# A change to a kernel

A Trainium2 kernel in Tile for eight cores. Each change is traced through the code before it is run; then its result is given, and at the end why.

## The inputs

From the reference program:

~~~python
D_MODEL = 1024
BATCH = 1
SEQ = 256
DEPTH = 2
N_MIXERS = 2
N_POOL_LAYERS = (DEPTH + 1) // 2
N_DN_LAYERS = DEPTH // 2
RMS_EPS = 1e-6
POOL_WINDOWS = (2, 4, 8, 16)
POOL_GROUPS = len(POOL_WINDOWS)
POOL_GROUP_DIM = D_MODEL // POOL_GROUPS
DN_HEAD_DIM = 128
DN_HEADS = D_MODEL // DN_HEAD_DIM
DN_KEY_DIM = DN_HEADS * DN_HEAD_DIM
DN_CONV = 4
DN_CHUNK = 64
DN_IN_DIM = 4 * DN_KEY_DIM + 2 * DN_HEADS
DENSE_FF = 2816
N_EXPERTS = 8
TOP_K = 2
EXPERT_FF = 3584
kernel_name = "hybrid_pool_gdn_moe_trunk"
_drawn_inputs = setup_float32
def setup_float32(seed: int = 0) -> dict:
    key = jax.random.key(0)
    ks = jax.random.split(key, 24)
    f32 = jnp.float32
    D = D_MODEL
    NP, ND = N_POOL_LAYERS, N_DN_LAYERS
    def nrm(k, shape, fan_in):
        return jax.random.normal(k, shape, f32) * (fan_in ** -0.5)
    def gain(k, shape):
        return 1.0 + 0.05 * jax.random.normal(k, shape, f32)
    dt = jnp.exp(jax.random.uniform(ks[10], (ND, DN_HEADS), f32,
                                    minval=math.log(1e-3), maxval=math.log(1e-1)))
    return {
        "x": jax.random.normal(ks[0], (BATCH, SEQ, D), f32),
        "norm_mix_g": gain(ks[1], (DEPTH, D)),
        "norm_ffn_g": gain(ks[2], (DEPTH, D)),
        "pool_w_in": nrm(ks[3], (NP, D, D), D),
        "pool_w_group": nrm(ks[4], (NP, POOL_GROUPS, POOL_GROUP_DIM, POOL_GROUP_DIM), POOL_GROUP_DIM),
        "pool_scale": gain(ks[5], (NP, D)),
        "dn_w_in": nrm(ks[6], (ND, D, DN_IN_DIM), D),
        "dn_conv_w": nrm(ks[7], (ND, DN_CONV, 3 * DN_KEY_DIM), DN_CONV),
        "dn_a_log": jnp.log(jax.random.uniform(ks[8], (ND, DN_HEADS), f32, minval=1.0, maxval=16.0)),
        "dn_dt_bias": dt + jnp.log(-jnp.expm1(-dt)),
        "dn_norm_g": gain(ks[9], (ND, DN_HEAD_DIM)),
        "dn_w_out": nrm(ks[11], (ND, DN_KEY_DIM, D), DN_KEY_DIM),
        "ffn_w_gate": nrm(ks[12], (NP, D, DENSE_FF), D),
        "ffn_w_up": nrm(ks[13], (NP, D, DENSE_FF), D),
        "ffn_w_down": nrm(ks[14], (NP, DENSE_FF, D), DENSE_FF),
        "moe_router_w": nrm(ks[15], (ND, D, N_EXPERTS), D),
        "moe_router_b": 0.01 * jax.random.normal(ks[16], (ND, N_EXPERTS), f32),
        "moe_w_gate": nrm(ks[17], (ND, N_EXPERTS, D, EXPERT_FF), D),
        "moe_w_up": nrm(ks[18], (ND, N_EXPERTS, D, EXPERT_FF), D),
        "moe_w_down": nrm(ks[19], (ND, N_EXPERTS, EXPERT_FF, D), EXPERT_FF),
        "final_norm_g": gain(ks[20], (D,)),
    }
def setup_float32(seed=0):
    import zlib
    import numpy as np
    out = dict(_drawn_inputs(seed))
    spreads = {}
    factors = {'moe_router_b': 2.815}
    for name, (base, spread) in spreads.items():
        noise = np.random.default_rng([zlib.crc32(name.encode()), seed]).standard_normal(out[name].shape)
        drawn = base * np.exp(spread * noise) if base else spread * noise
        out[name] = __import__('jax').numpy.asarray(drawn.astype(out[name].dtype))
    for name, factor in factors.items():
        out[name] = (out[name] * factor).astype(out[name].dtype)
    return out
def setup_inputs():
    return {k: jnp.asarray(v).astype(jnp.bfloat16) for k, v in setup_float32(0).items()}
~~~

## The kernel

This version passes the check below. Parts that the changes do not touch are left out, as marked.

~~~python
import numpy as np
import ml_dtypes
import concourse.bass as bass
from concourse import mybir
ALL = ("core_a", "core_b", "hbm")
F32 = mybir.dt.float32
BF = mybir.dt.bfloat16
I32 = mybir.dt.int32
OP = mybir.AluOpType
AF = mybir.ActivationFunctionType
GROUPS = [list(range(8))]
EPS = 1e-6
def input_shard_spec():
    return {
        "pool_w_in": (None, None, ("core_a", "core_b")),
        "pool_w_group": (None, ("core_a", "core_b"), None, "hbm"),
        "pool_scale": (None, ALL),
        "dn_a_log": (None, ALL),
        "dn_dt_bias": (None, ALL),
        "dn_w_out": (None, None, ALL),
        "ffn_w_gate": (None, None, ALL),
        "ffn_w_up": (None, None, ALL),
# ... lines 23 to 27 left out
def _tables():
    bf = ml_dtypes.bfloat16
    i = np.arange(128)
    I, J = i[:, None], i[None, :]
    cols = {}
    parts = []
    at = 0
    def add(name, a):
        nonlocal at
        a = np.asarray(a, np.float32)
        assert a.shape[0] == 128
        cols[name] = (at, at + a.shape[1])
        at += a.shape[1]
        parts.append(a)
    def twice(a):
        return np.concatenate([a, a], 1)
    bd = I // 16 == J // 16
# ... lines 45 to 52 left out
    split = at
    add("ustrict", (I < J))
    add("iota", np.broadcast_to(J, (128, 128)))
    for tt in range(2):
        m = np.zeros((128, 32))
        for r in range(128):
            m[r, tt * 16 + r % 16] = 1
        add("sel%d" % tt, m)
    add("pair", (I % 32 == J % 32) & (I < 64) & (J < 64))
# ... lines 62 to 70 left out
    mlow = np.zeros((8, 8), np.float32)
# ... lines 72 to 76 left out
def kernel(tc, ins, outs):
    nc = tc.nc
    V, S, T, G = nc.vector, nc.scalar, nc.tensor, nc.gpsimd
    const_np, cols, band_np, mlow_np, wide_np, split = _tables()
    const_d = nc.inline_tensor(const_np, name="k_const")
    ident_d = nc.inline_tensor(np.eye(128).astype(ml_dtypes.bfloat16), name="k_ident")
    band_d = nc.inline_tensor(band_np, name="k_band")
    mlow_d = nc.inline_tensor(mlow_np, name="k_mlow")
    wide_d = nc.inline_tensor(wide_np, name="k_wide")
    pid = nc.partition_id()
    x, out = ins["x"], outs[0]
    persist = tc.alloc_tile_pool(name="persist", bufs=1)
    psum = tc.alloc_tile_pool(name="psum", bufs=1, space=bass.MemoryType.PSUM)
    def ptile(shape, dt=F32, tag="ps", bufs=8):
        return psum.tile(shape, dt, tag=tag, bufs=bufs, name="ps")
    last_w = [None]
    def link(d, dep, kind, why):
        tc.add_manual_dep(
            d.ins, dep.ins.name,
            mybir.DependencyInfo(kind, mybir.DependencyReason.DATA),
            reason=why,
        )
    since, tabled = [], [None]
    def act(*a, **kw):
        d = S.activation(*a, **kw)
        if tabled[0] is not None:
            link(d, tabled[0], mybir.DependencyClass.NoSync, "table")
        since.append(d)
        return d
    def table(name):
        p = S.preload_act_table_set(name)
        for d in since:
            link(p, d, mybir.DependencyClass.NoSync, "table")
        if tabled[0] is not None:
            link(p, tabled[0], mybir.DependencyClass.NoSync, "table")
        since.clear()
        tabled[0] = p
        return p
    def wload(out_, in_, dep=None):
        d = nc.sync.dma_start(out=out_, in_=in_)
        if dep is not None:
            link(d, dep, mybir.DependencyClass.Sync, "pace")
        if last_w[0] is not None:
            link(d, last_w[0], mybir.DependencyClass.NoSync, "order")
        last_w[0] = d
        return d
    ident = persist.tile([128, 128], BF, name="ident")
    ctab = persist.tile([128, const_np.shape[1] - split], BF, name="ctab")
    gains = persist.tile([128, 32], F32, name="gains")
    gate_w = [persist.tile([128, 8, 896], BF, name="gw%d" % i) for i in range(3)]
    up_w = [persist.tile([128, 8, 896], BF, name="uw%d" % i) for i in range(3)]
    hT = [persist.tile([128, 8, 256], BF, name="hT%d" % i, tag="hT", bufs=2) for i in range(2)]
    hown = persist.tile([128, 256], F32, name="hown")
    ones_1 = persist.tile([128, 128], BF, name="ones_1")
    ones8 = persist.tile([8, 128], F32, name="ones8")
    epsc = persist.tile([128, 1], F32, name="epsc")
    rc = persist.tile([128, 2], F32, name="rc")
    rows = []
    rw = persist.tile([128, 8, 8], BF, name="rw")
    rbias = persist.tile([128, 8], BF, name="rbias")
    mlow = persist.tile([128, 8], F32, name="mlow")
    def C(name):
        a, b = cols[name]
        return ctab[:, a - split : b - split] if a >= split else dtab[:, a:b]
    G.memset(epsc[:], EPS)
    G.memset(ones8[:], 1.0)
    early = tc.alloc_tile_pool(name="early", bufs=1, side="left")
    dn = tc.alloc_tile_pool(name="dn", bufs=1, side="right")
    rb = dn.tile([128, 256], F32, name="rb")
    lrow = dn.tile([128, 256], F32, name="lrow")
    lcol = dn.tile([128, 2], F32, name="lcol")
    sqo = dn.tile([128, 256], BF, name="sqo")
    dtab = dn.tile([128, split], BF, name="dtab")
    table("natural_log_exp_and_others")
    def warm(n, dep, w=256):
        p_ = ptile([128, 256])
        for _ in range(n):
            d = T.matmul(p_[:, 0:w], ones_1[:], wide1[:, 0:w], start=True, stop=True)
            if dep is not None:
                link(d, dep, mybir.DependencyClass.NoSync, "warm")
            dep = d
        return dep
    wide1 = dn.tile([128, 256], BF, name="wide1")
# ... lines 160 to 162 left out
    xs = early.tile([128, 2, 1024], BF, name="xs", tag="xs")
    grow = early.tile([32, 128], BF, name="grow")
    crow = early.tile([12, 128], BF, name="crow")
    xo = early.tile([128, 2, 128], BF, name="xo")
    pw = early.tile([128, 8, 256], BF, name="pw")
    band = early.tile([128, 2, 256], BF, name="band")
    pg = early.tile([128, 2, 128], BF, name="pg")
    scol = early.tile([128, 1], BF, name="scol")
    alog = dn.tile([128, 1], BF, name="alog")
    dtb = dn.tile([128, 1], BF, name="dtb")
    ng = dn.tile([128, 128], BF, name="ng")
    fgate = early.tile([128, 8, 352], BF, name="fgate")
    fup = early.tile([128, 8, 352], BF, name="fup")
    dwin = dn.tile([128, 8, 528], BF, name="dwin")
    dwout = dn.tile([128, 8, 128], BF, name="dwout")
# ... lines 178 to 190 left out
    ps = ptile([128, 32], BF)
# ... lines 192 to 194 left out
    gown = persist.tile([128, 3], F32, name="gown")
    for i, row in enumerate((16, 8, 24)):
        V.tensor_copy(gown[:, i : i + 1], gains[:, bass.ds(pid + row, 1)])
    ss0 = early.tile([128, 2], F32, name="ss0")
    r0 = early.tile([128, 2], F32, name="r0")
    junks = early.tile([128, 2, 1024], BF, name="junks", tag="facts")
    xgT = early.tile([128, 8, 256], BF, name="xgT")
    act(junks[:, 0, :], xs[:, 0, :], AF.Square, accum_out=ss0[:, 0:1])
    for k in range(8):
        ps = ptile([128, 256], BF)
        for tt in range(2):
# ... lines 206 to 213 left out
    u = early.tile([128, 2, 256], BF, name="u")
    for tt in range(2):
        ps = ptile([128, 256])
# ... lines 217 to 219 left out
    mT = early.tile([128, 2, 256], BF, name="mT")
    for j in range(2):
        ps = ptile([128, 256])
        for tt in range(2):
# ... lines 224 to 228 left out
    xoT = early.tile([128, 256], F32, name="xoT")
    ps = ptile([128, 256], BF)
    for tt in range(2):
        T.transpose(ps[:, tt * 128 : tt * 128 + 128], xo[:, tt, :], ident[:])
    act(xoT[:], ps[:], AF.Copy)
    scf = early.tile([128, 1], F32, name="scf")
    V.tensor_copy(scf[:], scol[:])
    ps = ptile([128, 256])
# ... lines 237 to 239 left out
    def share(i, dst, nwarm=0):
        rows.append(persist.tile([8, 256], F32, name="rows%d" % i, tag="rows", bufs=2))
        rown = persist.tile([1, 256], F32, name="rown%d" % i, tag="rown")
        hsend = persist.tile([128, 256], BF, name="hsend%d" % i, tag="hsend")
# ... lines 244 to 246 left out
        mm = T.matmul(p_[:], ones_1[:, 0:1], sqo[:], start=True, stop=True)
        if nwarm:
            warm(nwarm, mm)
        mark = act(rown[:], p_[:], AF.Copy)
        with tc.collective(replica_groups=GROUPS, shared_outs=[dst, rows[i][:]], sems=2) as cc:
            a = cc.remote_dma_broadcast_einops(dst, hsend[:], remote_sem=cc.sems[0], repeat="R p f -> S p R f")
            b = cc.remote_dma_broadcast_einops(rows[i][:], rown[:], remote_sem=cc.sems[1], repeat="R p f -> S (R p) f")
            cc.wait_inc(cc.sems[0], a, acquire=[dst])
            cc.wait_inc(cc.sems[1], b, acquire=[rows[i][:]])
        return mark
    def rms_row(i):
        p_ = ptile([128, 256])
        T.matmul(p_[:], ones8[:], rows[i][:], start=True, stop=True)
        act(lrow[:], p_[:], AF.Ln, scale=1.0 / 1024, bias=epsc[:])
        act(rb[:], lrow[:], AF.Exp, scale=-0.5)
    def rms_col(i, lc):
        p_ = ptile([128, 2])
        for tt in range(2):
            T.matmul(p_[:, tt : tt + 1], rows[i][:, tt * 128 : tt * 128 + 128], ones8[:, 0:1], start=True, stop=True)
        act(lc[:], p_[:], AF.Ln, scale=1.0 / 1024, bias=epsc[:])
        act(rc[:], lc[:], AF.Exp, scale=-0.5)
    mark = share(0, hT[0][:], 8)
    fdown = early.tile([128, 3, 8, 128], BF, name="fdown", tag="xs")
# ... lines 270 to 283 left out
    fact = early.tile([128, 3, 256], BF, name="fact")
    facts = early.tile([128, 3, 8, 256], BF, name="facts", tag="facts")
    rms_row(0)
    table("silu_and_others")
    with tc.collective(replica_groups=GROUPS, shared_outs=[facts[:]], sems=3) as cc:
        incs = []
        for m in range(3):
# ... lines 291 to 295 left out
            gu = early.tile([128, 2, 256], BF, name="gu", bufs=2)
            V.tensor_tensor(gu[0:n, 0], ps[0:n, 0], rb[0:n], OP.mult)
            V.tensor_tensor(gu[0:n, 1], ps[0:n, 1], rb[0:n], OP.mult)
            sg = early.tile([128, 256], BF, name="sg", bufs=2)
# ... lines 300 to 307 left out
        for m in range(3):
            n = min(128, 352 - 128 * m)
            cc.wait_inc(cc.sems[m], incs[m], acquire=[facts[0:n, m]])
    warm(6, mm)
    for s in (2, 3):
# ... lines 313 to 317 left out
    ps = ptile([128, 256])
# ... lines 319 to 323 left out
    mark = share(1, hT[1][:], 10)
    early.release()
    latel = tc.alloc_tile_pool(name="latel", bufs=1, side="left", reuse_waits="tile")
    gate_w.append(latel.tile([128, 8, 896], BF, name="gw3"))
    up_w.append(latel.tile([128, 8, 896], BF, name="uw3"))
# ... lines 329 to 331 left out
    down_w = [latel.tile([128, 28, 512], BF, name="dw0")]
    pending = []
    for i in range(4):
        for kk in range(4):
            for t_, d_ in ((gate_w[i], wg_d), (up_w[i], wu_d)):
                pending.append((t_[:, 2 * kk : 2 * kk + 2], d_[:, 2 * kk : 2 * kk + 2, 896 * i : 896 * i + 896]))
    for i in range(7):
        pending.append((down_w[0][:, 4 * i : 4 * i + 4], wd_d[:, 4 * i : 4 * i + 4, 0:512]))
    def pump(n, dep):
        for _ in range(min(n, len(pending))):
            o_, i_ = pending.pop(0)
            wload(o_, i_, dep)
            dep = None
    def idle(d):
        link(d, mark, mybir.DependencyClass.NoSync, "idle")
        return d
    dwab = dn.tile([128, 8, 2], BF, name="dwab")
    idle(V.tensor_copy(dwab[:, :, 0], dwin[:, :, bass.ds(pid + 520, 1)].rearrange("p a o -> p (a o)")))
    idle(V.tensor_scalar(dwab[:, :, 1], dwin[:, :, bass.ds(pid + 512, 1)].rearrange("p a o -> p (a o)"), -1.0, None, OP.mult))
    expa = dn.tile([128, 2], F32, name="expa")
    idle(act(expa[:, 0:1], alog[:], AF.Exp))
    idle(V.tensor_scalar(expa[:, 1:2], expa[:, 0:1], -1.0, None, OP.mult))
    dtb2 = dn.tile([128, 2], F32, name="dtb2")
    G.memset(dtb2[:], 0.0)
    idle(V.tensor_copy(dtb2[:, 0:1], dtb[:]))
    cwf = dn.tile([128, 12], F32, name="cwf")
    ps = ptile([128, 12], BF)
    T.transpose(ps[:], crow[:], ident[0:12, 0:12])
    idle(V.tensor_copy(cwf[:], ps[:]))
    dg = dn.tile([128, 12, 128], BF, name="dg")
    for i in (1, 4, 7, 10, 0, 3, 6, 9, 2, 5, 8, 11):
        idle(V.tensor_scalar(dg[:, i, :], ident[:], cwf[:, i : i + 1], None, OP.mult))
    uneg = dn.tile([128, 128], F32, name="uneg")
    idle(V.tensor_scalar(uneg[:], C("uincl"), expa[:, 1:2], None, OP.mult))
    aneg = dn.tile([128, 128], F32, name="aneg")
    idle(V.tensor_copy(aneg[:], expa[:, 1:2].broadcast_to([128, 128])))
    onesp = dn.tile([128, 2, 128], F32, name="onesp")
    G.memset(onesp[:, 0], 1.0)
    G.memset(onesp[:, 1], -1.0)
    spad = dn.tile([128, 3, 260], BF, name="spad")
# ... lines 372 to 374 left out
    wload(rw[:], ins["moe_router_w"][0].rearrange("(k p) c -> p k c", p=128))
    pump(21, None)
    h2 = hT[1]
    def flat(t):
        return t[:].rearrange("p a b -> p (a b)")
    def project(s):
        p_ = ptile([128, 256])
        for k in range(8):
            T.matmul(p_[:], dwin[:, k, s * 128 : s * 128 + 128], h2[:, k, :], start=k == 0, stop=k == 7)
        return p_
    psab = ptile([128, 2, 2])
    for tt in range(2):
# ... lines 387 to 393 left out
    xab = dn.tile([128, 2, 2], F32, name="xab")
    for tt in range(2):
        V.scalar_tensor_tensor(xab[:, tt, :], psab[:, tt, :], rc[:, tt : tt + 1], dtb2[:], OP.mult, OP.add)
    nab = dn.tile([128, 2, 2], F32, name="nab")
# ... lines 398 to 400 left out
    sp = dn.tile([128, 2, 2], F32, name="sp")
    V.scalar_tensor_tensor(sp[:], xab[:], 0.0, nab[:], OP.max, OP.add)
    V.tensor_tensor(spad[:, 0, 4:260], pq_[:], rb[:], OP.mult)
    act3 = dn.tile([128, 3, 256], BF, name="act3")
    def conv(s):
        p_ = ptile([128, 256])
        for j in range(4):
            T.matmul(p_[:], dg[:, j * 3 + s, :], spad[:, s, 1 + j : 257 + j], start=j == 0, stop=j == 3)
        return p_
    def sigm(src, shape):
        e = dn.tile([128, 256], F32, name="sge", tag="sge", bufs=3)
        e_ = e[:].rearrange("p (a b) -> p a b", a=2) if len(shape) == 3 else e[:]
        act(e_, src, AF.Exp, scale=-1.0)
        act(e[:], e[:], AF.Ln, bias=1.0)
        act(e[:], e[:], AF.Exp, scale=-1.0)
        return e
# ... lines 417 to 419 left out
    sqk = dn.tile([128, 2, 256], BF, name="sqk")
    V.tensor_tensor(sqk[:, 1, :], act3[:, 1, :], act3[:, 1, :], OP.mult)
    nsb = dn.tile([128, 2], F32, name="nsb")
    V.tensor_scalar(nsb[:], sp[:, :, 1], -1.0, None, OP.mult)
    a1 = dn.tile([128, 2, 128], F32, name="a1")
    a2 = dn.tile([128, 2, 128], F32, name="a2")
    for tt in range(2):
        V.tensor_scalar(a1[:, tt, :], uneg[:], sp[:, tt, 0:1], None, OP.mult)
    for tt in range(2):
# ... lines 429 to 432 left out
    gcs = dn.tile([128, 3], F32, name="gcs")
    V.tensor_copy(gcs[:], pgc[:, 0:3])
    ngc = dn.tile([128, 2], F32, name="ngc")
    V.tensor_scalar(ngc[:], pgc[:, 0:2], -1.0, None, OP.mult)
    alc = dn.tile([128, 2], F32, name="alc")
    V.tensor_tensor(alc[:], gcs[:, 0:2], nsb[:], OP.add)
    pv = project(2)
    V.tensor_tensor(spad[:, 2, 4:260], pv[:], rb[:], OP.mult)
    def both(m):
        return m.unsqueeze(1).broadcast_to([128, 2, 128])
    def coeff(name, ones, rhs, mask, bias):
        p_ = ptile([128, 2, 128])
        T.matmul(flat(p_), ones, flat(rhs), start=True, stop=False)
        T.matmul(flat(p_), ident[:], C(mask), start=False, stop=True)
        e_ = dn.tile([128, 2, 128], BF, name=name)
        for tt in range(2):
            act(e_[:, tt, :], p_[:, tt, :], AF.Exp, bias=bias[:, tt : tt + 1])
        return e_
    pkn = ptile([128, 256])
    T.matmul(pkn[:], ones_1[:], sqk[:, 1, :], start=True, stop=True)
    krow = dn.tile([128, 256], F32, name="krow", tag="sge", bufs=3)
    act(krow[:], pkn[:], AF.Ln, bias=epsc[:])
    act(krow[:], krow[:], AF.Exp, scale=-0.5)
    kn = dn.tile([128, 256], BF, name="kn")
    V.tensor_tensor(kn[:], act3[:, 1, :], krow[:], OP.mult)
    E = coeff("E", onesp[:, 1], a1, "nlow", alc)
    ET = coeff("ET", onesp[:, 0], a2, "nup", ngc)
    Eb = dn.tile([128, 2, 128], BF, name="Eb")
    ETb = dn.tile([128, 2, 128], BF, name="ETb")
# ... lines 462 to 464 left out
    for tt in range(2):
        c = slice(tt * 128, tt * 128 + 128)
        T.matmul(psg[:, tt, :], kn[:, c], kn[:, c], start=True, stop=True)
    def dtile(name, bufs=1, w=128):
        return dn.tile([128, 2, w], BF, name=name, tag=name, bufs=bufs)
    def evac(eng, dst, src, scale=1.0):
        if eng is S:
            act(dst, src, AF.Copy, scale=scale)
        else:
            V.tensor_copy(dst, src)
# ... lines 475 to 477 left out
    M = dtile("M")
    V.scalar_tensor_tensor(M[:], psg[:], -1.0, E[:], OP.mult, OP.mult)
    def square(Bx, Nx, both=True):
        pa = ptile([128, 2, 128])
        pb = ptile([128, 2, 128]) if both else None
        for tt in range(2):
            T.matmul(pa[:, tt, :], Nx[:, tt, :], Bx[:, tt, :], start=True, stop=True)
            if both:
                T.matmul(pb[:, tt, :], Bx[:, tt, :], Nx[:, tt, :], start=True, stop=True)
        return pa, pb
# ... lines 488 to 494 left out
    beta = dn.tile([128, 2], F32, name="beta")
    act(beta[:], nsb[:], AF.Exp)
    kds = dn.tile([128, 1], F32, name="kds")
    act(kds[:], ngc[:, 0:1], AF.Exp, bias=gcs[:, 2:3])
    bg1 = dn.tile([128, 1], F32, name="bg1")
    act(bg1[:], alc[:, 1:2], AF.Exp)
    pa, pb = square(B2, N2)
    px = ptile([128, 2, 128])
    for tt in range(2):
# ... lines 504 to 512 left out
    for tt in range(2):
        T.transpose(ptk[:, tt, :], kn[:, tt * 128 : tt * 128 + 128], ident[:])
    for tt in range(2):
        T.transpose(ptk[:, 2 + tt, :], act3[:, 2, tt * 128 : tt * 128 + 128], ident[:])
    kdec = dn.tile([128, 128], BF, name="kdec")
    bb = dn.tile([128, 384], BF, name="bb")
    pa, _ = square(B4, N4, False)
    px = ptile([128, 2, 128])
    for tt in range(2):
# ... lines 522 to 528 left out
    for tt in range(2):
# ... lines 530 to 533 left out
    px = ptile([128, 2, 128])
    for tt in range(2):
# ... lines 536 to 541 left out
    e = sigm(pcq[:], [128, 256])
    def rhs(y, tt):
        return y[:, 0:128] if tt == 0 else y[:, 128:384]
    pe, ps32, ps64 = (ptile([128, 2, 128]) for _ in range(3))
    py = ptile([128, 384])
    for tt in range(2):
# ... lines 548 to 555 left out
    for tt in range(2):
        T.matmul(rhs(py, tt), P16[:, tt, :], rhs(bb, tt), start=True, stop=True)
    y16 = dn.tile([128, 384], BF, name="y16")
# ... lines 559 to 561 left out
    py = ptile([128, 384])
    for tt in range(2):
# ... lines 564 to 569 left out
    for tt in range(2):
        T.matmul(rhs(py, tt), E16[:, tt, :], rhs(y16, tt), start=True, stop=True)
    y32 = dn.tile([128, 384], BF, name="y32")
    evac(V, y32[:], py[:])
    QD = coeff("QD", onesp[:, 0], a1, "nupi", ngc)
    pe = ptile([128, 2, 128])
    py = ptile([128, 384])
    for tt in range(2):
# ... lines 578 to 582 left out
    y64 = dn.tile([128, 384], BF, name="y64")
# ... lines 584 to 586 left out
    egr = dn.tile([128, 128], F32, name="egr")
# ... lines 588 to 590 left out
    for tt in range(2):
        c = slice(tt * 128, tt * 128 + 128)
        T.matmul(pq[:, tt, :], kn[:, c], act3[:, 0, c], start=True, stop=True)
    pv0 = ptile([128, 128])
    T.matmul(pv0[:], E64[:, 0, :], y64[:, 0:128], start=True, stop=True)
    vn0 = dn.tile([128, 128], BF, name="vn0")
# ... lines 597 to 599 left out
    w1 = dn.tile([128, 128], BF, name="w1")
    act(w1[:], pw1[:], AF.Copy, scale=-1.0)
    qkd = dn.tile([128, 2, 128], BF, name="qkd")
# ... lines 603 to 605 left out
    st = dn.tile([128, 128], BF, name="st")
    V.tensor_copy(st[:], pst[:])
    qg = dn.tile([128, 128], BF, name="qg")
    V.tensor_tensor(qg[:], act3[:, 0, 128:256], egr[:], OP.mult)
    pqn = ptile([128, 2])
    for tt in range(2):
        T.matmul(pqn[:, tt : tt + 1], sqk[:, 0, tt * 128 : tt * 128 + 128], ones_1[:, 0:1], start=True, stop=True)
    qeps = dn.tile([128, 2], F32, name="qeps")
# ... lines 614 to 619 left out
    vn1 = dn.tile([128, 128], BF, name="vn1")
# ... lines 621 to 624 left out
    for tt in range(2):
        for k in range(8):
            T.matmul(psz[:, tt, :], h2[:, k, tt * 128 : tt * 128 + 128], dwin[:, k, 384:512], start=k == 0, stop=k == 7)
    zr = dn.tile([128, 2, 128], F32, name="zr")
    V.tensor_tensor(zr[:], psz[:], rc[:].unsqueeze(2).broadcast_to([128, 2, 128]), OP.mult)
    e = sigm(zr[:], [128, 2, 128])
    zg = dn.tile([128, 2, 128], F32, name="zg")
    G.tensor_tensor(zr[:], zr[:], ng[:].unsqueeze(1).broadcast_to([128, 2, 128]), OP.mult)
    G.tensor_tensor(flat(zg), flat(zr), e[:], OP.mult)
    oT = dn.tile([128, 2, 128], BF, name="oT")
    og = dn.tile([128, 2, 128], BF, name="og")
    so = dn.tile([128, 2], F32, name="so")
    ro = dn.tile([128, 2], F32, name="ro")
    oj = dn.tile([128, 128], BF, name="oj")
    oTs = persist.tile([128, 2, 8, 128], BF, name="oTs", tag="hT", bufs=2)
    with tc.collective(replica_groups=GROUPS, shared_outs=[oTs[:]], sems=2) as cc:
        incs = []
        for tt in range(2):
# ... lines 643 to 652 left out
        for tt in range(2):
            cc.wait_inc(cc.sems[tt], incs[tt], acquire=[oTs[:, tt]])
    warm(6, mm)
    pump(1, mark)
    ps = ptile([128, 2, 128])
    for tt in range(2):
# ... lines 659 to 661 left out
    hT.append(persist.tile([128, 8, 256], BF, name="hT2", tag="hT", bufs=2))
    mark = share(2, hT[2][:], 8)
    dn.release()
    later = tc.alloc_tile_pool(name="later", bufs=1, side="right", reuse_waits="tile")
    down_w.append(later.tile([128, 28, 512], BF, name="dw1"))
    idsel = later.tile([128, 1024], BF, name="idsel")
    fg = later.tile([64, 512], BF, name="fg")
    hob = later.tile([128, 256], BF, name="hob")
    wload(ctab[:], const_d[:, split:], mark)
    wload(rbias[:], ins["moe_router_b"].broadcast_to([128, 8]))
    wload(mlow[:], mlow_d[bass.ds(pid, 1), :].broadcast_to([128, 8]))
    pump(99, None)
    wload(idsel[:], wide_d[:, bass.ds(896 - pid * 128, 1024)])
    for h in range(2):
        wload(
            fg[32 * h : 32 * h + 32, :],
            ins["final_norm_g"].rearrange("(o c) -> o c", o=2)[h : h + 1, :].broadcast_to([32, 512]),
# ... lines 679 to 681 left out
    h3 = hT[2]
    V.tensor_copy(hob[:], hown[:])
    rl = later.tile([128, 2], F32, name="rl")
    psl = ptile([128, 2, 8])
    for tt in range(2):
# ... lines 687 to 689 left out
    hn = later.tile([128, 2, 1024], BF, name="hn", tag="hn")
    for tt in range(2):
        ps = ptile([128, 1024], BF)
        for k in range(8):
            T.transpose(ps[:, k * 128 : k * 128 + 128], h3[:, k, tt * 128 : tt * 128 + 128], ident[:])
        act(hn[:, tt, :], ps[:], AF.Copy, scale=rc[:, tt : tt + 1])
    L = later.tile([128, 2, 8], F32, name="L")
    mx = later.tile([128, 2, 8], F32, name="mx")
    eqm = later.tile([128, 2, 8], F32, name="eqm")
    lo = later.tile([128, 2], F32, name="lo")
    rank = later.tile([128, 2], F32, name="rank")
    sel = later.tile([128, 2], F32, name="sel")
    selb = later.tile([128, 2], BF, name="selb")
    xg = later.tile([128, 2], F32, name="xg")
    gt = later.tile([128, 2], F32, name="gt")
    rbf = later.tile([128, 8], F32, name="rbf")
    V.tensor_copy(rbf[:], rbias[:])
    for tt in range(2):
        V.scalar_tensor_tensor(L[:, tt, :], psl[:, tt, :], rc[:, tt : tt + 1], rbf[:], OP.mult, OP.add)
    V.tensor_copy(lo[:], L[:, :, bass.ds(pid, 1)].rearrange("p a o -> p (a o)"))
    for tt in range(2):
        V.scalar_tensor_tensor(eqm[:, tt, :], L[:, tt, :], lo[:, tt : tt + 1], mlow[:], OP.is_equal, OP.mult)
        V.scalar_tensor_tensor(eqm[:, tt, :], L[:, tt, :], lo[:, tt : tt + 1], eqm[:, tt, :], OP.is_gt, OP.add)
    V.tensor_reduce(rank[:], eqm[:], mybir.AxisListType.X, OP.add)
    V.tensor_scalar(sel[:], rank[:], 1.5, None, OP.is_lt)
    V.tensor_copy(selb[:], sel[:])
# ... lines 716 to 719 left out
    pos = later.tile([128, 4], F32, name="pos")
    V.tensor_copy(pos[:], pspos[:])
    cnt = later.tile([128, 1], I32, name="cnt")
    V.tensor_tensor(cnt[:], pos[:, 2:3], pos[:, 3:4], OP.add)
    for tt in range(2):
        V.max(mx[:, tt, :], L[:, tt, :])
    V.tensor_tensor(xg[:], mx[:, :, 0], mx[:, :, 1], OP.add)
    V.scalar_tensor_tensor(xg[:], lo[:], 2.0, xg[:], OP.mult, OP.subtract)
    act(gt[:], xg[:], AF.Exp, scale=-1.0)
    act(gt[:], gt[:], AF.Ln, bias=1.0)
    act(gt[:], gt[:], AF.Exp, scale=-1.0)
    table("silu_and_others")
    acts = later.tile([128, 28, 128], BF, name="acts", tag="acts")
    Pm = later.tile([128, 2, 128], BF, name="Pm")
    Pgm = later.tile([128, 2, 128], BF, name="Pgm")
    PgT = later.tile([128, 256], BF, name="PgT")
    part = persist.tile([128, 2, 1024], BF, name="part", tag="hT", bufs=2)
    extra = persist.tile([128, 2, 1024], BF, name="extra", tag="hT", bufs=2)
    G.memset(extra[:], 0.0)
    pos2 = later.tile([128, 2], F32, name="pos2")
    def expert(pos_, dst, base):
        for tt in range(2):
            V.tensor_scalar(Pm[:, tt, :], C("iota"), pos_[:, tt : tt + 1], sel[:, tt : tt + 1], OP.is_equal, OP.mult)
        X = later.tile([128, 8, 128], BF, name="X", tag="X")
        px = [ptile([128, 4, 128]) for _ in range(2)]
        for k in range(8):
            for tt in range(2):
                T.matmul(px[k // 4][:, k % 4, :], hn[:, tt, k * 128 : k * 128 + 128], Pm[:, tt, :], start=tt == 0, stop=tt == 1)
        V.tensor_copy(X[:, 0:4, :], px[0][:])
        act(X[:, 4:8, :], px[1][:], AF.Copy)
        for tt in range(2):
            V.tensor_scalar(Pgm[:, tt, :], Pm[:, tt, :], gt[:, tt : tt + 1], None, OP.mult)
        pt = ptile([128, 256], BF)
        for tt in range(2):
            T.transpose(pt[:, tt * 128 : tt * 128 + 128], Pgm[:, tt, :], ident[:])
        V.tensor_copy(PgT[:], pt[:])
        for m in range(0, 28, 2):
            pgu = ptile([128, 2, 2, 128])
            for mm in range(2):
                i, c = (m + mm) // 7, ((m + mm) % 7) * 128
                for gu_, w in enumerate((gate_w, up_w)):
                    for k in range(8):
                        T.matmul(pgu[:, gu_, mm, :], w[i][:, k, c : c + 128], X[:, k, :], start=k == 0, stop=k == 7)
            sg = later.tile([128, 2, 128], BF, name="sgm", bufs=3)
            act(sg[:], pgu[:, 0], AF.Silu)
            V.tensor_tensor(acts[:, m : m + 2, :], sg[:], pgu[:, 1], OP.mult)
        ye = later.tile([128, 1024], BF, name="ye", tag="X")
        for h in range(2):
            py = ptile([128, 512])
            for m in range(28):
                T.matmul(py[:], acts[:, m, :], down_w[h][:, m, :], start=m == 0, stop=m == 27)
            if h:
                act(ye[:, 512:1024], py[:], AF.Copy)
            else:
                V.tensor_copy(ye[:, 0:512], py[:])
            for tt in range(2):
                po_ = ptile([128, 512])
                if base is not None:
                    T.matmul(po_[:], hob[:, tt * 128 : tt * 128 + 128], idsel[:, h * 512 : h * 512 + 512], start=True, stop=False)
                T.matmul(po_[:], PgT[:, tt * 128 : tt * 128 + 128], ye[:, h * 512 : h * 512 + 512], start=base is None, stop=True)
                o_ = dst[:, tt, h * 512 : h * 512 + 512]
                if base is not None:
                    V.tensor_tensor(o_, po_[:], base[:, tt, h * 512 : h * 512 + 512], OP.add)
                else:
                    V.tensor_copy(o_, po_[:])
    cv = nc.values_load(cnt[0:1, 0:1], min_val=0, max_val=256)
    with tc.If(cv > 128):
        V.tensor_scalar(pos2[:], pos[:, 0:2], -128.0, None, OP.add)
        expert(pos2, extra, None)
    expert(pos, part, extra)
    table("natural_log_exp_and_others")
    recv = later.tile([128, 2, 1024], BF, name="recv", tag="hn")
    with tc.collective(replica_groups=GROUPS, shared_outs=[recv[:]], sems=1) as cc:
        inc = cc.remote_dma_broadcast_einops(
            recv[:], part[:], remote_sem=cc.sems[0], rearrange="R (S p) t f -> S (R p) t f"
        )
        cc.wait_inc(cc.sems[0], inc, acquire=[recv[:]])
    pf = ptile([64, 512])
    for h in range(2):
        for tt in range(2):
            T.matmul(pf[32 * h : 32 * h + 32, :], C("sel%d" % tt), recv[:, tt, h * 512 : h * 512 + 512], start=tt == 0, stop=tt == 1)
    fj = later.tile([64, 512], BF, name="fj")
    fs = later.tile([64, 1], F32, name="fs")
    act(fj[:], pf[:], AF.Square, accum_out=fs[:])
    pairf = later.tile([64, 64], F32, name="pairf")
    V.tensor_scalar(pairf[:], C("pair")[0:64, 0:64], 1.0 / 1024, None, OP.mult)
    psr = ptile([64, 1])
    T.matmul(psr[:], pairf[:], fs[:], start=True, stop=True)
    fr = later.tile([64, 1], F32, name="fr")
    V.tensor_scalar(fr[:], psr[:], EPS, None, OP.add)
    act(fr[:], fr[:], AF.Ln)
    act(fr[:], fr[:], AF.Exp, scale=-0.5)
    fin = later.tile([64, 512], BF, name="fin")
    V.scalar_tensor_tensor(fin[:], pf[:], fr[:], fg[:], OP.mult, OP.mult)
    fall = later.tile([64, 8, 512], BF, name="fall", tag="acts")
    with tc.collective(replica_groups=GROUPS, shared_outs=[fall[:]], sems=1) as cc:
        inc = cc.remote_dma_broadcast_einops(fall[:], fin[:], remote_sem=cc.sems[0], repeat="R p f -> S p R f")
        cc.wait_inc(cc.sems[0], inc, acquire=[fall[:]])
    for h in range(2):
        for tt in range(2):
            eng = nc.sync if tt else nc.scalar
            eng.dma_start(
                out=out[0, tt * 128 : tt * 128 + 128, h * 512 : h * 512 + 512].rearrange("(r p) f -> p r f", p=16),
                in_=fall[32 * h + 16 * tt : 32 * h + 16 * tt + 16],
            )
# ... lines 825 to 829 left out
~~~

## The check

Each version is built for the chip and then run in the instruction-level simulator with its race detector on. The run must end, and the outputs must be finite and agree with the reference within bounds. A version can fail by a data race, a semaphore race, a deadlock, NaN or inf, wrong values, a read of memory that it has not written, or a refusal by the build. The simulator fills memory that was never written with NaN and refuses most reads of bytes that still belong to an earlier tile. Tile gives a tile its slot at its first write; tiles of one tag take their slots in the order in which the code first writes them, while other ready work may be reordered; a deadlock over slots is found when the kernel is built. The race detector takes semaphore waits and drains, with what follows from them, as order. Queue order serves between TensorE's matmuls and transposes, except in the row-tile case below; on another engine it does not order a compute instruction's write after an earlier compute instruction's read, whatever the distance. It also counts as data races, when nothing orders them, two engines on one PSUM bank and 32-partition quadrant, reads included; two matmuls from different row tiles of one tiling mode into one bank and quadrant; and two Pool instructions in which different Q7 cores both read or both write the same 16 partitions, the cores being counted from each operand's start partition. A wait on an engine's compute instruction covers its earlier compute instructions. Most reads of SBUF or PSUM bytes last written under another tensor's name are refused, padding included.

## Change 1, to the kernel above

~~~diff
--- before.py
+++ after.py
@@ -56,9 +56,9 @@
     for tt in range(2):
         m = np.zeros((128, 32))
         for r in range(128):
-            m[r, tt * 16 + r % 16] = 1
+            m[r, 2 * (r % 16) + tt] = 1
         add("sel%d" % tt, m)
-    add("pair", (I % 32 == J % 32) & (I < 64) & (J < 64))
+    add("pair", I % 32 == J % 32)
     const = np.concatenate(parts, 1).astype(bf)
     t = np.arange(256)
     band = np.zeros((8, 256, 256), np.float32)
@@ -132,7 +132,8 @@
     epsc = persist.tile([128, 1], F32, name="epsc")
     rc = persist.tile([128, 2], F32, name="rc")
     rows = []
-    rw = persist.tile([128, 8, 8], BF, name="rw")
+    rw = persist.tile([128, 8, 9], BF, name="rw")
+    rbf = persist.tile([128, 9], F32, name="rbf")
     rbias = persist.tile([128, 8], BF, name="rbias")
     mlow = persist.tile([128, 8], F32, name="mlow")
     def C(name):
@@ -372,8 +373,11 @@
     G.memset(spad[:], 0.0)
     wload(ng[:], ins["dn_norm_g"].broadcast_to([128, 128]), mark)
     wload(dwout[:], ins["dn_w_out"][0].rearrange("(k p) c -> p k c", p=128))
-    wload(rw[:], ins["moe_router_w"][0].rearrange("(k p) c -> p k c", p=128))
-    pump(21, None)
+    wload(rw[:, :, 0:8], ins["moe_router_w"][0].rearrange("(k p) c -> p k c", p=128))
+    wload(ctab[:], const_d[:, split:])
+    wload(rbias[:], ins["moe_router_b"].broadcast_to([128, 8]))
+    wload(mlow[:], mlow_d[bass.ds(pid, 1), :].broadcast_to([128, 8]))
+    pump(17, None)
     h2 = hT[1]
     def flat(t):
         return t[:].rearrange("p a b -> p (a b)")
@@ -591,6 +595,9 @@
     for tt in range(2):
         c = slice(tt * 128, tt * 128 + 128)
         T.matmul(pq[:, tt, :], kn[:, c], act3[:, 0, c], start=True, stop=True)
+    V.tensor_copy(rw[:, :, 8:9], rw[:, :, bass.ds(pid, 1)])
+    V.tensor_copy(rbf[:, 0:8], rbias[:])
+    V.tensor_copy(rbf[:, 8:9], rbias[:, bass.ds(pid, 1)])
     pv0 = ptile([128, 128])
     T.matmul(pv0[:], E64[:, 0, :], y64[:, 0:128], start=True, stop=True)
     vn0 = dn.tile([128, 128], BF, name="vn0")
@@ -665,163 +672,195 @@
     later = tc.alloc_tile_pool(name="later", bufs=1, side="right", reuse_waits="tile")
     down_w.append(later.tile([128, 28, 512], BF, name="dw1"))
     idsel = later.tile([128, 1024], BF, name="idsel")
-    fg = later.tile([64, 512], BF, name="fg")
+    fg = later.tile([128, 256], BF, name="fg")
     hob = later.tile([128, 256], BF, name="hob")
-    wload(ctab[:], const_d[:, split:], mark)
-    wload(rbias[:], ins["moe_router_b"].broadcast_to([128, 8]))
-    wload(mlow[:], mlow_d[bass.ds(pid, 1), :].broadcast_to([128, 8]))
-    pump(99, None)
+    pump(99, mark)
     wload(idsel[:], wide_d[:, bass.ds(896 - pid * 128, 1024)])
-    for h in range(2):
+    for q in range(4):
         wload(
-            fg[32 * h : 32 * h + 32, :],
-            ins["final_norm_g"].rearrange("(o c) -> o c", o=2)[h : h + 1, :].broadcast_to([32, 512]),
+            fg[32 * q : 32 * q + 32, :],
+            ins["final_norm_g"].rearrange("(o c) -> o c", o=4)[q : q + 1, :].broadcast_to([32, 256]),
         )
     for i in range(7):
         wload(down_w[1][:, 4 * i : 4 * i + 4], wd_d[:, 4 * i : 4 * i + 4, 512:1024])
     h3 = hT[2]
     V.tensor_copy(hob[:], hown[:])
+    acts = later.tile([128, 28, 128], BF, name="acts", tag="acts")
+    extra = later.tile([128, 2, 256], BF, name="extra")
+    G.memset(acts[:], 0.0)
+    G.memset(extra[:], 0.0)
     rl = later.tile([128, 2], F32, name="rl")
-    psl = ptile([128, 2, 8])
+    psl = ptile([128, 2, 9])
     for tt in range(2):
         for k in range(8):
             T.matmul(psl[:, tt, :], h3[:, k, tt * 128 : tt * 128 + 128], rw[:, k, :], start=k == 0, stop=k == 7)
     rms_col(2, rl)
+    table("silu_and_others")
     hn = later.tile([128, 2, 1024], BF, name="hn", tag="hn")
     for tt in range(2):
         ps = ptile([128, 1024], BF)
         for k in range(8):
-            T.transpose(ps[:, k * 128 : k * 128 + 128], h3[:, k, tt * 128 : tt * 128 + 128], ident[:])
+            mm = T.transpose(ps[:, k * 128 : k * 128 + 128], h3[:, k, tt * 128 : tt * 128 + 128], ident[:])
         act(hn[:, tt, :], ps[:], AF.Copy, scale=rc[:, tt : tt + 1])
-    L = later.tile([128, 2, 8], F32, name="L")
-    mx = later.tile([128, 2, 8], F32, name="mx")
+    L = later.tile([128, 2, 9], F32, name="L")
     eqm = later.tile([128, 2, 8], F32, name="eqm")
-    lo = later.tile([128, 2], F32, name="lo")
     rank = later.tile([128, 2], F32, name="rank")
     sel = later.tile([128, 2], F32, name="sel")
     selb = later.tile([128, 2], BF, name="selb")
-    xg = later.tile([128, 2], F32, name="xg")
-    gt = later.tile([128, 2], F32, name="gt")
-    rbf = later.tile([128, 8], F32, name="rbf")
-    V.tensor_copy(rbf[:], rbias[:])
     for tt in range(2):
         V.scalar_tensor_tensor(L[:, tt, :], psl[:, tt, :], rc[:, tt : tt + 1], rbf[:], OP.mult, OP.add)
-    V.tensor_copy(lo[:], L[:, :, bass.ds(pid, 1)].rearrange("p a o -> p (a o)"))
-    for tt in range(2):
-        V.scalar_tensor_tensor(eqm[:, tt, :], L[:, tt, :], lo[:, tt : tt + 1], mlow[:], OP.is_equal, OP.mult)
-        V.scalar_tensor_tensor(eqm[:, tt, :], L[:, tt, :], lo[:, tt : tt + 1], eqm[:, tt, :], OP.is_gt, OP.add)
+    for tt in range(2):
+        V.scalar_tensor_tensor(eqm[:, tt, :], L[:, tt, 0:8], L[:, tt, 8:9], mlow[:], OP.is_equal, OP.mult)
+        V.scalar_tensor_tensor(eqm[:, tt, :], L[:, tt, 0:8], L[:, tt, 8:9], eqm[:, tt, :], OP.is_gt, OP.add)
     V.tensor_reduce(rank[:], eqm[:], mybir.AxisListType.X, OP.add)
+    V.tensor_scalar(selb[:], rank[:], 1.5, None, OP.is_lt)
     V.tensor_scalar(sel[:], rank[:], 1.5, None, OP.is_lt)
-    V.tensor_copy(selb[:], sel[:])
     pspos = ptile([128, 4])
     T.matmul(pspos[:, 0:2], C("ustrict"), selb[:], start=True, stop=False)
     T.matmul(pspos[:, 1:2], ones_1[:], selb[:, 0:1], start=False, stop=True)
     T.matmul(pspos[:, 2:4], ones_1[:], selb[:], start=True, stop=True)
     pos = later.tile([128, 4], F32, name="pos")
     V.tensor_copy(pos[:], pspos[:])
-    cnt = later.tile([128, 1], I32, name="cnt")
-    V.tensor_tensor(cnt[:], pos[:, 2:3], pos[:, 3:4], OP.add)
-    for tt in range(2):
-        V.max(mx[:, tt, :], L[:, tt, :])
-    V.tensor_tensor(xg[:], mx[:, :, 0], mx[:, :, 1], OP.add)
-    V.scalar_tensor_tensor(xg[:], lo[:], 2.0, xg[:], OP.mult, OP.subtract)
-    act(gt[:], xg[:], AF.Exp, scale=-1.0)
-    act(gt[:], gt[:], AF.Ln, bias=1.0)
-    act(gt[:], gt[:], AF.Exp, scale=-1.0)
-    table("silu_and_others")
-    acts = later.tile([128, 28, 128], BF, name="acts", tag="acts")
     Pm = later.tile([128, 2, 128], BF, name="Pm")
     Pgm = later.tile([128, 2, 128], BF, name="Pgm")
     PgT = later.tile([128, 256], BF, name="PgT")
-    part = persist.tile([128, 2, 1024], BF, name="part", tag="hT", bufs=2)
-    extra = persist.tile([128, 2, 1024], BF, name="extra", tag="hT", bufs=2)
-    G.memset(extra[:], 0.0)
+    X = later.tile([128, 8, 128], BF, name="X")
+    ye = later.tile([128, 1024], BF, name="ye")
+    partA = persist.tile([128, 2, 768], BF, name="partA", tag="hT", bufs=2)
+    partB = later.tile([128, 2, 256], BF, name="partB")
+    gt = later.tile([128, 2], F32, name="gt")
     pos2 = later.tile([128, 2], F32, name="pos2")
-    def expert(pos_, dst, base):
+    cnt = later.tile([128, 1], F32, name="cnt")
+    arm_f = later.tile([128, 1], F32, name="arm_f")
+    arm_i = later.tile([128, 1], I32, name="arm_i")
+    def choose(pos_):
         for tt in range(2):
             V.tensor_scalar(Pm[:, tt, :], C("iota"), pos_[:, tt : tt + 1], sel[:, tt : tt + 1], OP.is_equal, OP.mult)
-        X = later.tile([128, 8, 128], BF, name="X", tag="X")
-        px = [ptile([128, 4, 128]) for _ in range(2)]
-        for k in range(8):
-            for tt in range(2):
-                T.matmul(px[k // 4][:, k % 4, :], hn[:, tt, k * 128 : k * 128 + 128], Pm[:, tt, :], start=tt == 0, stop=tt == 1)
-        V.tensor_copy(X[:, 0:4, :], px[0][:])
-        act(X[:, 4:8, :], px[1][:], AF.Copy)
+    def gather():
+        for half in range(2):
+            px = ptile([128, 4, 128])
+            for k in range(4):
+                for tt in range(2):
+                    kk = 4 * half + k
+                    T.matmul(px[:, k, :], hn[:, tt, kk * 128 : kk * 128 + 128], Pm[:, tt, :], start=tt == 0, stop=tt == 1)
+            if half:
+                act(X[:, 4:8, :], px[:], AF.Copy)
+            else:
+                V.tensor_copy(X[:, 0:4, :], px[:])
+    def gated():
         for tt in range(2):
             V.tensor_scalar(Pgm[:, tt, :], Pm[:, tt, :], gt[:, tt : tt + 1], None, OP.mult)
         pt = ptile([128, 256], BF)
         for tt in range(2):
             T.transpose(pt[:, tt * 128 : tt * 128 + 128], Pgm[:, tt, :], ident[:])
         V.tensor_copy(PgT[:], pt[:])
+    def gate_up(n):
         for m in range(0, 28, 2):
             pgu = ptile([128, 2, 2, 128])
             for mm in range(2):
                 i, c = (m + mm) // 7, ((m + mm) % 7) * 128
-                for gu_, w in enumerate((gate_w, up_w)):
+                for j, w in enumerate((gate_w, up_w)):
                     for k in range(8):
-                        T.matmul(pgu[:, gu_, mm, :], w[i][:, k, c : c + 128], X[:, k, :], start=k == 0, stop=k == 7)
+                        T.matmul(pgu[:, j, mm, 0:n], w[i][:, k, c : c + 128], X[:, k, 0:n], start=k == 0, stop=k == 7)
             sg = later.tile([128, 2, 128], BF, name="sgm", bufs=3)
-            act(sg[:], pgu[:, 0], AF.Silu)
-            V.tensor_tensor(acts[:, m : m + 2, :], sg[:], pgu[:, 1], OP.mult)
-        ye = later.tile([128, 1024], BF, name="ye", tag="X")
-        for h in range(2):
-            py = ptile([128, 512])
+            act(sg[:, :, 0:n], pgu[:, 0, :, 0:n], AF.Silu)
+            V.tensor_tensor(acts[:, m : m + 2, 0:n], sg[:, :, 0:n], pgu[:, 1, :, 0:n], OP.mult)
+    def down(q, n, dst, resid, base):
+        pd = ptile([128, 2, 128])
+        for j in range(2):
+            c = (q % 2) * 256 + j * 128
             for m in range(28):
-                T.matmul(py[:], acts[:, m, :], down_w[h][:, m, :], start=m == 0, stop=m == 27)
-            if h:
-                act(ye[:, 512:1024], py[:], AF.Copy)
-            else:
-                V.tensor_copy(ye[:, 0:512], py[:])
-            for tt in range(2):
-                po_ = ptile([128, 512])
-                if base is not None:
-                    T.matmul(po_[:], hob[:, tt * 128 : tt * 128 + 128], idsel[:, h * 512 : h * 512 + 512], start=True, stop=False)
-                T.matmul(po_[:], PgT[:, tt * 128 : tt * 128 + 128], ye[:, h * 512 : h * 512 + 512], start=base is None, stop=True)
-                o_ = dst[:, tt, h * 512 : h * 512 + 512]
-                if base is not None:
-                    V.tensor_tensor(o_, po_[:], base[:, tt, h * 512 : h * 512 + 512], OP.add)
-                else:
-                    V.tensor_copy(o_, po_[:])
-    cv = nc.values_load(cnt[0:1, 0:1], min_val=0, max_val=256)
-    with tc.If(cv > 128):
-        V.tensor_scalar(pos2[:], pos[:, 0:2], -128.0, None, OP.add)
-        expert(pos2, extra, None)
-    expert(pos, part, extra)
+                T.matmul(pd[:, j, 0:n], down_w[q // 2][:, m, c : c + 128], acts[:, m, 0:n], start=m == 0, stop=m == 27)
+        yT = later.tile([128, 2, 128], BF, name="yT", bufs=2)
+        act(yT[:, :, 0:n], pd[:, :, 0:n], AF.Copy)
+        pt = ptile([128, 256], BF)
+        for j in range(2):
+            T.transpose(pt[0:n, j * 128 : j * 128 + 128], yT[:, j, 0:n], ident[:])
+        c = slice(q * 256, q * 256 + 256)
+        V.tensor_copy(ye[0:n, c], pt[0:n])
+        pp = ptile([128, 2, 256])
+        for tt in range(2):
+            if resid:
+                T.matmul(pp[:, tt, :], hob[:, tt::2], idsel[:, c], start=True, stop=False)
+            T.matmul(pp[:, tt, :], PgT[0:n, tt::2], ye[0:n, c], start=not resid, stop=True)
+        if base is not None:
+            V.tensor_tensor(dst, pp[:], base, OP.add)
+        else:
+            V.tensor_copy(dst, pp[:])
+    def part_q(q):
+        return partA[:, :, q * 256 : q * 256 + 256] if q < 3 else partB[:]
+    choose(pos)
+    V.tensor_tensor(cnt[:], pos[:, 2:3], pos[:, 3:4], OP.add)
+    V.tensor_scalar(arm_f[:], cnt[:], 96.5, None, OP.is_lt)
+    for lim in (112.5, 128.5):
+        V.scalar_tensor_tensor(arm_f[:], cnt[:], lim, arm_f[:], OP.is_lt, OP.add)
+    V.tensor_copy(arm_i[:], arm_f[:])
+    eng = (mybir.EngineType.PE, mybir.EngineType.Activation, mybir.EngineType.DVE)
+    regs = nc.values_load(arm_i[0:1, 0:1], engines=eng, min_val=0, max_val=3)
+    sw = {e_: regs for e_ in eng}
+    tc.switch_hint(sw, 4, label="cap")
+    gather()
+    mx = later.tile([128, 2, 8], F32, name="mx")
+    xg = later.tile([128, 2], F32, name="xg")
+    for tt in range(2):
+        V.max(mx[:, tt, :], L[:, tt, 0:8])
+    V.tensor_tensor(xg[:], mx[:, :, 0], mx[:, :, 1], OP.add)
+    V.scalar_tensor_tensor(xg[:], L[:, :, 8], 2.0, xg[:], OP.mult, OP.subtract)
+    act(gt[:], xg[:], AF.Tanh, scale=0.5)
+    V.tensor_scalar(gt[:], gt[:], 0.5, 0.5, OP.mult, OP.add)
+    gated()
+    for arm in tc.Switch(sw, 4, hint="cap"):
+        n = (128, 128, 112, 96)[arm]
+        if arm == 0:
+            V.tensor_scalar(pos2[:], pos[:, 0:2], -128.0, None, OP.add)
+            choose(pos2)
+            gather()
+            gated()
+            gate_up(n)
+            for q in range(4):
+                down(q, n, part_q(q) if q < 3 else extra[:], False, None)
+            choose(pos)
+            gather()
+            gated()
+        gate_up(n)
+        for q in range(3):
+            down(q, n, part_q(q), True, part_q(q) if arm == 0 else None)
     table("natural_log_exp_and_others")
-    recv = later.tile([128, 2, 1024], BF, name="recv", tag="hn")
-    with tc.collective(replica_groups=GROUPS, shared_outs=[recv[:]], sems=1) as cc:
-        inc = cc.remote_dma_broadcast_einops(
-            recv[:], part[:], remote_sem=cc.sems[0], rearrange="R (S p) t f -> S (R p) t f"
-        )
-        cc.wait_inc(cc.sems[0], inc, acquire=[recv[:]])
-    pf = ptile([64, 512])
-    for h in range(2):
-        for tt in range(2):
-            T.matmul(pf[32 * h : 32 * h + 32, :], C("sel%d" % tt), recv[:, tt, h * 512 : h * 512 + 512], start=tt == 0, stop=tt == 1)
-    fj = later.tile([64, 512], BF, name="fj")
-    fs = later.tile([64, 1], F32, name="fs")
+    down(3, 128, part_q(3), True, extra[:])
+    recvA = later.tile([128, 2, 768], BF, name="recvA", tag="hn")
+    recvB = later.tile([128, 2, 256], BF, name="recvB")
+    with tc.collective(replica_groups=GROUPS, shared_outs=[recvA[:], recvB[:]], sems=2) as cc:
+        pat = "R (S p) t f -> S (R p) t f"
+        ia = cc.remote_dma_broadcast_einops(recvA[:], partA[:], remote_sem=cc.sems[0], rearrange=pat)
+        ib = cc.remote_dma_broadcast_einops(recvB[:], partB[:], remote_sem=cc.sems[1], rearrange=pat)
+        cc.wait_inc(cc.sems[0], ia, acquire=[recvA[:]])
+        cc.wait_inc(cc.sems[1], ib, acquire=[recvB[:]])
+    pf = ptile([128, 256])
+    for q in range(4):
+        for tt in range(2):
+            src = recvA[:, tt, q * 256 : q * 256 + 256] if q < 3 else recvB[:, tt, :]
+            T.matmul(pf[32 * q : 32 * q + 32, :], C("sel%d" % tt), src, start=tt == 0, stop=tt == 1, tile_position=(0, 32 * q))
+    fj = later.tile([128, 256], BF, name="fj")
+    fs = later.tile([128, 1], F32, name="fs")
     act(fj[:], pf[:], AF.Square, accum_out=fs[:])
-    pairf = later.tile([64, 64], F32, name="pairf")
-    V.tensor_scalar(pairf[:], C("pair")[0:64, 0:64], 1.0 / 1024, None, OP.mult)
-    psr = ptile([64, 1])
+    pairf = later.tile([128, 128], F32, name="pairf")
+    V.tensor_copy(pairf[:], C("pair"))
+    psr = ptile([128, 1])
     T.matmul(psr[:], pairf[:], fs[:], start=True, stop=True)
-    fr = later.tile([64, 1], F32, name="fr")
-    V.tensor_scalar(fr[:], psr[:], EPS, None, OP.add)
-    act(fr[:], fr[:], AF.Ln)
+    fr = later.tile([128, 1], F32, name="fr")
+    act(fr[:], psr[:], AF.Ln, scale=1.0 / 1024, bias=epsc[:])
     act(fr[:], fr[:], AF.Exp, scale=-0.5)
-    fin = later.tile([64, 512], BF, name="fin")
+    fin = later.tile([128, 256], BF, name="fin")
     V.scalar_tensor_tensor(fin[:], pf[:], fr[:], fg[:], OP.mult, OP.mult)
-    fall = later.tile([64, 8, 512], BF, name="fall", tag="acts")
+    fall = later.tile([128, 8, 256], BF, name="fall", tag="acts")
     with tc.collective(replica_groups=GROUPS, shared_outs=[fall[:]], sems=1) as cc:
         inc = cc.remote_dma_broadcast_einops(fall[:], fin[:], remote_sem=cc.sems[0], repeat="R p f -> S p R f")
         cc.wait_inc(cc.sems[0], inc, acquire=[fall[:]])
-    for h in range(2):
-        for tt in range(2):
-            eng = nc.sync if tt else nc.scalar
-            eng.dma_start(
-                out=out[0, tt * 128 : tt * 128 + 128, h * 512 : h * 512 + 512].rearrange("(r p) f -> p r f", p=16),
-                in_=fall[32 * h + 16 * tt : 32 * h + 16 * tt + 16],
-            )
+    for q in range(4):
+        (nc.sync if q % 2 else nc.scalar).dma_start(
+            out=out[0, :, q * 256 : q * 256 + 256].rearrange("(r i) f -> i r f", i=32),
+            in_=fall[32 * q : 32 * q + 32],
+        )
     later.release()
     latel.release()
     psum.release()
~~~

### Trace

1. The hunks in order.
 - `_tables`: `sel%d` sets column `2*(r%16)+tt`; `pair` covers all 128 rows. Widths are unchanged.
 - persist: `rw` is [128,8,9], and `rbf` [128,9] moves there.
 - Loads: `rw[:, :, 0:8]`, with `ctab`, `rbias` and `mlow` loaded earlier; `pump(17)`.
 - Three V copies fill `rw[..., 8]` and `rbf`.
 - `later`: `fg` is [128,256]; new tiles are `extra`, `partB`, `recvB`, `yT`, `arm_f` and `arm_i`; `X` and `ye` have separate tags; `partA` uses tag `hT`, `recvA` tag `hn`, `fall` tag `acts`.
 - Routing takes its own logit from column 8; the gate uses Tanh.
 - `tc.If` becomes a four-arm `tc.Switch`, and `down` works in four quarters.
 - The tail runs on 128 rows, with two semaphores for the exchange collective and four output DMAs.

2. Tables and token order. Partition i of `pp[:, tt, :]` comes from `PgT[0:n, tt::2]`, so it is token 2i+tt. Core S receives partitions 16S..16S+15, at rows R*16+p of `recvA`. `sel` sends row r to output 2(r%16)+tt, so core S holds token 32S+2p+tt at row 2p+tt. For S=0, p=0, tt=1 that is row 1, token 1; for S=7, p=15, tt=1 it is row 31, token 255. The output uses `"(r i) f -> i r f", i=32`, token 32r+i. The order agrees.

3. `pair` and the norm. `fs` row 32q+i holds quarter q of token i. `I % 32 == J % 32` sums four quarters, and `act(fr, psr, AF.Ln, scale=1.0/1024, bias=epsc)` gives the mean plus epsilon. `fg` rows 32q..32q+31 hold quarter q of the gain. This closes.

4. Moved loads. Is `ctab`, `rbias` or `mlow` read before its load? All reads follow in code: `rbias` in `V.tensor_copy(rbf[:, 0:8], rbias[:])`, `ctab` through `C("ustrict")`, `mlow` in the rank. All three are persist tiles, written under their own names. `rw` column 8 is written by `V.tensor_copy(rw[:, :, 8:9], ...)` before the nine-column matmul reads it. The pending list has 32+7=39 items: 17, then 1, then the other 21, in list order.

5. Logits. `psl` is [128,2,9], 72 bytes of one bank. Groups tt=0 and tt=1 run one after the other, so the second start clears bits only. L column 8 must equal L column pid bit for bit for `is_equal` and `is_gt`. Both columns have the same bf16 weights, activations, scale and bias, and the same accumulation order over k. Only a simulator whose sums depend on column position could break this, and no printed line shows that.

6. Gate. xg = 2*own - (max1+max2). The old form was 1/(1+exp(-xg)); the new form is 0.5*tanh(xg/2)+0.5, the same function. Whether the named set holds Tanh the Trainium skill does not say; it says that the compiler places loads before the activations that need one.

7. Arms. count 90 gives 1+1+1=3, n=96; count 112 gives 2, n=112; count 128 gives 1, n=128; count 129 gives 0. Positions 0..count-1 fit each n. In arm 0, `pos2` selects the tokens from 128 on, the first results go to `part_q(q)` and `extra`, and the second pass adds `part_q(q)` as base. The last quarter adds `extra`, zeroed by `G.memset(extra[:], 0.0)` in the other arms. This closes.

8. Unwritten bytes at n=96. `gate_up` writes `acts[:, m:m+2, 0:96]`, while the outside `down(3, 128, ...)` reads all 128 columns. `G.memset(acts[:], 0.0)` wrote the rest under the name `acts`. `pd[:, :, 0:n]`, `yT[:, :, 0:n]` and `pt[0:n]` are read only where written. `sg` and `pgu` are cut to n as well. No uncovered read.

9. PSUM and legality. Every new tile is at most 2 KiB per partition: `pgu` 2048, `pp` 2048, `pd` 1024. PE transposes write bf16, unit step, even runs. The `pf` matmuls use column tiles 0, 32, 64, 96 with the one row tile at 0; each group lies in its own quadrant, so one group's start does not clear another's bits. G touches no PSUM.

10. Slot rotation on `hT`, bufs=2: hT0 slot 0, hT1 slot 1, oTs slot 0, hT2 slot 1, partA slot 0. `oTs` was consumed before `hT2` was shared. `recvA` replaces `hn` after the last `gather`. No cycle appears. The two remote transfers have separate semaphores and separate waits.

11. Space, in `later`. Removed: `fg` 1024 to 512, `fj` 1024 to 512, `fin` 1024 to 512, and the `acts` slot from 8192 (old `fall`, 8*512*2) to 7168. Added: `ye` 2048, `partB` 1024, `extra` 1024, `recvB` 1024, `yT` 2*512, `pairf` +256. Net growth is about 3.8 KiB. Was there room? The total is added up.

12. persist bytes per partition, tiles rounded to 32: weights 6*14336=86016; `hT` 8192; `ident` 256; `ctab` 448*2=896; `gains` 128; `hown` 1024; `ones_1` 256; `ones8` 512; `rows` 2048; `rown` 1024; `hsend` 512; `rw` 160, `rbf` 64, and five small tiles 160. Sum 101248. `latel`: 2*14336+28672=57344.

13. `later`: `dw1` 28672, `idsel` 2048, `fg` 512, `hob` 512, `hn` 4096, `acts` 7168, `Pm`, `Pgm` and `PgT` 1536, `X` 2048, `ye` 2048, `partB` 1024, `extra` 1024, `sgm` 1536, `yT` 1024, `recvB` 1024, `fj` 512, `pairf` 512, `fin` 512. That is 55808. The small tiles are `L` 96, `mx` 64, `eqm` 64 and thirteen of 32, together 640. Sum 56448.

14. Total: 101248+57344+56448=215040 bytes, 210 KiB. The Trainium skill's SBUF page puts the usable size at about 208 KiB, 212992 bytes, after the 16 KiB scratch. The same sum for the old kernel is 101120+57344+52576=211040, which fits with 1952 to spare. So the new total is over by 2048. persist, latel and later are live together, and the tags in question differ, so no slot is shared among `X`, `ye`, `extra`, `partB` and `recvB`.

15. Weighing. Routing, arms, token order, PSUM and semaphores close. The remaining doubts are the bitwise equality of step 5 and the "about" in the limit. The space overflow is met first, at the build, and does not depend on the schedule. The forecast is a refusal for lack of SBUF; if the limit were slightly larger, the riskiest access would be the 128-column read of `acts` after a 96-column arm, closed by the memset.

Verdict before the run: the build refuses it (chance of passing: 42 in 100).

### Result

The version was refused by the build.

~~~text
ValueError: Not enough space for pool "later" with 55.125 kb per partition, max_allocated=0 in MemoryType.SB. There was 52.96875 kb per partition left
Pool allocated at kernel.py:672
~~~

## Trying a fix

Steps 13 and 14 found it: the sum of 56448 bytes is exactly the 55.125 KB of pool `later`, while 52.96875 KB is 54240 bytes. At least 2208 bytes must go. Tail tiles `recvB`, `fj`, `pairf` and `fin` can take slots of finished routing tiles, without shrinking data.

~~~diff
--- before.py
+++ after.py
@@ -722,8 +722,8 @@
     pos = later.tile([128, 4], F32, name="pos")
     V.tensor_copy(pos[:], pspos[:])
-    Pm = later.tile([128, 2, 128], BF, name="Pm")
-    Pgm = later.tile([128, 2, 128], BF, name="Pgm")
-    PgT = later.tile([128, 256], BF, name="PgT")
-    X = later.tile([128, 8, 128], BF, name="X")
+    Pm = later.tile([128, 2, 128], BF, name="Pm", tag="Pm")
+    Pgm = later.tile([128, 2, 128], BF, name="Pgm", tag="Pgm")
+    PgT = later.tile([128, 256], BF, name="PgT", tag="PgT")
+    X = later.tile([128, 8, 128], BF, name="X", tag="X")
     ye = later.tile([128, 1024], BF, name="ye")
     partA = persist.tile([128, 2, 768], BF, name="partA", tag="hT", bufs=2)
@@ -829,5 +829,5 @@
     down(3, 128, part_q(3), True, extra[:])
     recvA = later.tile([128, 2, 768], BF, name="recvA", tag="hn")
-    recvB = later.tile([128, 2, 256], BF, name="recvB")
+    recvB = later.tile([128, 2, 256], BF, name="recvB", tag="X")
     with tc.collective(replica_groups=GROUPS, shared_outs=[recvA[:], recvB[:]], sems=2) as cc:
         pat = "R (S p) t f -> S (R p) t f"
@@ -841,8 +841,8 @@
             src = recvA[:, tt, q * 256 : q * 256 + 256] if q < 3 else recvB[:, tt, :]
             T.matmul(pf[32 * q : 32 * q + 32, :], C("sel%d" % tt), src, start=tt == 0, stop=tt == 1, tile_position=(0, 32 * q))
-    fj = later.tile([128, 256], BF, name="fj")
+    fj = later.tile([128, 256], BF, name="fj", tag="Pgm")
     fs = later.tile([128, 1], F32, name="fs")
     act(fj[:], pf[:], AF.Square, accum_out=fs[:])
-    pairf = later.tile([128, 128], F32, name="pairf")
+    pairf = later.tile([128, 128], F32, name="pairf", tag="Pm")
     V.tensor_copy(pairf[:], C("pair"))
     psr = ptile([128, 1])
@@ -851,5 +851,5 @@
     act(fr[:], psr[:], AF.Ln, scale=1.0 / 1024, bias=epsc[:])
     act(fr[:], fr[:], AF.Exp, scale=-0.5)
-    fin = later.tile([128, 256], BF, name="fin")
+    fin = later.tile([128, 256], BF, name="fin", tag="PgT")
     V.scalar_tensor_tensor(fin[:], pf[:], fr[:], fg[:], OP.mult, OP.mult)
     fall = later.tile([128, 8, 256], BF, name="fall", tag="acts")
~~~

Sharing saves 1024 bytes for `recvB` and 512 each for `fj`, `pairf` and `fin`: 56448 - 2560 = 53888, which is 352 under 54240. `X`, `Pm` and `Pgm` end in the arms and `PgT` in the last `down`, all before their successors, and each successor is fully written. Releases after a `Switch` are the new risk, though `recvA` already takes the slot of `hn` that way. Hidden faults in the arms or in the logit equality weigh more. Chance of passing: 72 in 100.

The patched version passed the check.

The run confirms that the pool now fits and that slots last used inside the `Switch` arms pass to the tail tiles without a race in this check; the patched version was not run on a chip. The patch cures the fault and keeps the whole change. It adds an order: `pairf` must now wait for the last read of `Pm`. Instead of `recvB`, `partB` could likely take tag "X", but no run tested that.

## Why change 1 failed

The rule that decides comes from the message: a pool must fit in what the pools live beside it leave, counted per partition.

Before the change, `later` came to 52576 bytes, because `X` and `ye` shared one slot under tag "X" and the tail used the slots of "hn" and "acts". The change splits the first pair and adds tiles, a net growth of 3872 bytes, while `rw` and `rbf` take 96 more in persist.

On a chip. The build refuses this version, so no program exists and nothing reaches a chip.

The trace in hindsight. The forecast was right, and steps 13 and 14 decide. Step 12's persist sum recounts to 101248. Step 14's "over by 2048" is false: the shortfall is 2208, since the printed tiles and 208 KiB are 160 bytes too generous, a gap that may lie in left-out lines. Also in step 14, the old kernel's "101120" should be 101152 (`rw` 128 instead of 160, no `rbf` 64), so "211040" is 211072 and "1952 to spare" is 1920 by the trace's own limit. The patched version keeps the routing lines and passed, so the equality that step 5 left open did no harm in the simulator on these inputs.

To carry over. When a change splits a shared tag or adds tiles in a nearly full pool, sum the pool in bytes, rounded per tile and per buffer, and compare it with what persist and the other live pools leave, counting a margin for a limit known only as "about".
